# A change to a kernel

A Trainium2 kernel in Tile. Each change is traced through the code before it is run; then its result is given, and at the end why.

## The inputs

From the reference program:

~~~python
D_MODEL = 1024
BATCH = 1
SEQ = 256
DEPTH = 2
GRID_W = 64
ROPE_THETA = 10000.0
EPS = 1e-6
Q_BLOCK = 128
MLA_HEADS = 8
MLA_Q_LORA = 256
MLA_KV_LORA = 128
MLA_NOPE = 64
MLA_ROPE = 32
MLA_V = 64
MLA_QK = MLA_NOPE + MLA_ROPE
GQA_HEADS = 8
GQA_KV_HEADS = 2
GQA_HEAD_DIM = 64
POOL_WINDOWS = (2, 4, 8, 16)
POOL_GROUPS = 4
POOL_GROUP = 128
POOL_WIDTH = POOL_GROUPS * POOL_GROUP
N_BRANCH = 3
MLA_OUT = MLA_HEADS * MLA_V
GQA_OUT = GQA_HEADS * GQA_HEAD_DIM
D_FF = 2816
CONV_W = 3
IN_SIZES = (MLA_Q_LORA, MLA_KV_LORA, MLA_ROPE,
            GQA_HEADS * GQA_HEAD_DIM, GQA_KV_HEADS * GQA_HEAD_DIM, GQA_KV_HEADS * GQA_HEAD_DIM,
            POOL_WIDTH, N_BRANCH * D_MODEL)
IN_WIDTH = (MLA_Q_LORA + MLA_KV_LORA + MLA_ROPE
            + (GQA_HEADS + 2 * GQA_KV_HEADS) * GQA_HEAD_DIM
            + POOL_WIDTH + N_BRANCH * D_MODEL)
PLE_DIM = 256
HEAD_DIM = 64
DIFF_HEADS = 4
DSA_HEADS = 8
IDX_HEADS = 8
IDX_DIM = 64
TOPK_MAX = 256
N_GROUPS = 4
D_EXPERT = 256
def setup_inputs(seed=0):
    out = dict(first_inputs(seed))
    for name, value in second_inputs(seed + 1).items():
        if name != "x":
            out[name + "_2"] = value
    return out
def setup_inputs(seed=0):
    import zlib
    import numpy as np
    out = dict(_drawn_inputs(seed))
    spreads = {}
    factors = {'mla_q_norm_g': 2.944,
     'mla_q_head_g': 2.921,
     'mla_k_head_g': 2.713,
     'gqa_q_head_g': 3.018,
     'gqa_k_head_g': 2.96,
     'ffn_conv_b': 2.801,
     'diff_subln_g_2': 8.0,
     'ln1_g_2': 2.866,
     'ln1_b_2': 2.937,
     'b_route_group_2': 8.0,
     'b_route_expert_2': 8.0,
     'ln2_g_2': 3.539,
     'ln2_b_2': 3.038}
    for name, (base, spread) in spreads.items():
        noise = np.random.default_rng([zlib.crc32(name.encode()), seed]).standard_normal(out[name].shape)
        drawn = base * np.exp(spread * noise) if base else spread * noise
        out[name] = __import__('jax').numpy.asarray(drawn.astype(out[name].dtype))
    for name, factor in factors.items():
        out[name] = (out[name] * factor).astype(out[name].dtype)
    return out
~~~

## The kernel

This version passes the check below. Parts that the changes do not touch are left out, as marked.

~~~python
import math
from contextlib import ExitStack
import numpy as np
import concourse.bass as bass
import concourse.tile as tile
from concourse import mybir
F32 = mybir.dt.float32
F32R = mybir.dt.float32r
I32 = mybir.dt.int32
AF = mybir.ActivationFunctionType
ALU = mybir.AluOpType
AX = mybir.AxisListType
PSUM = bass.MemoryType.PSUM
P = 128
S = 256
D = 1024
DEPTH = 2
DFF = 2816
EPS = 1e-6
LN_EPS = 1e-5
NEG = -1e30
ALPHA = (2 * DEPTH) ** 0.25
CAP = 32
TOPK = 64
# ... lines 25 to 32 stand in the diff
    def __init__(self, net, xf, w_gate, c0, branches, order):
        self.net, self.xf, self.wg, self.c0, self.br, self.order = net, xf, w_gate, c0, branches, order
        self.g, self.m, self.parts = {}, [None, None], None
    def gate(self, b, cb):
        def f():
            net = self.net
            g = self.g[b, cb] = net.big([P, 4, S], name="gate")
            def done(j, ps):
                net.nc.scalar.activation(g[:, 2 * j:2 * j + 2], ps, AF.Tanh, scale=0.5)
            net.proj_feat(self.xf, self.wg, 8, self.c0 + 1024 * b + 512 * cb, done)
        return f
    def add(self, b, cb):
        def f():
            net = self.net
            nc = net.nc
            w, o = self.br[b]
            first, last = b == self.order[0], b == self.order[-1]
            if first:
                self.m[cb] = net.big([P, 4, S], name="m")
            if last and self.parts is None:
                self.parts = net.new_h()
            def done(j, ps):
                g = self.g[b, cb][:, 2 * j:2 * j + 2]
                m = self.m[cb][:, 2 * j:2 * j + 2]
                if first:
                    nc.vector.scalar_tensor_tensor(m, g, 1.0, ps, op0=ALU.add, op1=ALU.mult)
                    return
                u = net.t2([P, 2, S])
                nc.vector.scalar_tensor_tensor(u, g, 1.0, ps, op0=ALU.add, op1=ALU.mult)
                nc.gpsimd.tensor_add(m, m, u)
                if last:
                    hh, ll = (p[:, 4 * cb + 2 * j:4 * cb + 2 * j + 2] for p in self.parts)
                    nc.scalar.activation(hh, m, AF.Copy, scale=0.5)
                    nc.vector.scalar_tensor_tensor(ll, m, 0.5, hh.bitcast(F32), op0=ALU.mult, op1=ALU.subtract)
            net.proj_feat(lambda k: (o[0][:, k], o[1][:, k]), w, 4, 512 * cb, done)
        return f
class Net:
    def __init__(self, ctx, tc, ins, out, ring=6, hl=4, nb4=13, dbg=None):
# ... lines 71 to 77 stand in the diff
        self.b2 = pool("b2", 10)
        self.xp = pool("xp", 1)
        self.tp = pool("tp", 2)
        self.acc = pool("acc", 4, space=PSUM)
        self.w = pool("w", 4, space=PSUM)
        self.n = 0
        self.nsplit = 0
        self.nev = 0
        self.pts = {}
        self.n_ring, self.n_hl = ring, hl
        self.ahead = []
    def nm(self, s):
        self.n += 1
        return f"{s}_{self.n}"
    def big(self, shape, dt=F32, name="b"):
        return self.b4.tile(shape, dt, tag="b4", name=self.nm(name))
    def tmp(self, tag, shape, dt=F32, bufs=None):
        return self.tp.tile(shape, dt, tag=tag, name=self.nm(tag), **({"bufs": bufs} if bufs else {}))
    def t2(self, shape, dt=F32):
        return self.b2.tile(shape, dt, tag="b2", name=self.nm("t2"))
    def pacc(self):
        return self.acc.tile([P, 512], F32, tag="acc", name=self.nm("acc"))
    def pw(self):
        return self.w.tile([P, 512], F32, tag="w", name=self.nm("w"))
    def load_raw(self, src, shape):
        t = self.ring.tile([P, 2048], F32, tag="ring", name=self.nm("ring"))
# ... lines 104 to 112 left out
    def block(self, src):
        w, k0, nk, c0, n = src
        return self.i[w[0]][w[1]][k0 * P:(k0 + nk) * P, c0:c0 + n].rearrange("(k p) f -> p k f", p=P)
    def load_ahead(self, srcs):
        for src in srcs:
            self.ahead.append((src, self.load_raw(self.block(src), src[2::2])))
    def new_parts(self):
        t = self.hl.tile([P, 2, 1024], F32R, tag="HL", name=self.nm("HL"))
        return t[:, 0], t[:, 1]
    def unit(self, src):
# ... lines 123 to 127 left out
        for k in range(0, a, step):
            m = min(step, a - k)
            hv, lv = (t[:, :m * per].rearrange("p (a b) -> p a b", a=m) for t in self.new_parts())
            nc.scalar.copy(hv, v[:, k:k + m])
# ... lines 132 to 136 left out
    def mm3(self, out, a, b, start, stop):
        mm = self.nc.tensor.matmul
        mm(out, a[0], b[0], start=start, stop=False)
        mm(out, a[0], b[1], start=False, stop=False)
        mm(out, a[1], b[0], start=False, stop=stop)
    def proj_tok(self, xs, w, nk, c0, n, done):
        acc = [self.pacc() for _ in range(2)]
        step = min(4, nk)
        for k0 in range(0, nk, step):
            u = self.unit((w, k0, step, c0, n))
            for t in range(2):
                for k in range(step):
                    self.mm3(acc[t][:, :n], xs(k0 + k, t), u[k], k0 + k == 0, k0 + k == nk - 1)
        for t in range(2):
            done(t, acc[t])
    def proj_feat(self, x, w, nk, c0, done):
        n = 2048 // nk
        for c in range(0, 512, n):
            u = self.unit((w, 0, nk, c0 + c, n))
            for j in range(n // 256):
                ps = self.pacc()
                self.feat_pair(ps, x, u, 256 * j)
                done((c + 256 * j) // 256, ps.rearrange("p (a b) -> p a b", a=2))
    def feat_pair(self, ps, x, u, c):
        for f in range(2):
            for k in range(len(u)):
                wt = [part[:, c + f * P:c + (f + 1) * P] for part in u[k]]
                self.mm3(ps[:, f * S:(f + 1) * S], wt, x(k), k == 0, k == len(u) - 1)
    def proj_full(self, xs, srcs, nu, done):
        acc = [[self.pacc() for _ in range(2)] for _ in range(2)]
        for i in range(nu):
            self.full_step(acc, xs, srcs(i), i, nu)
        for t in range(2):
            for c in range(2):
                done(t, c, acc[t][c])
    def full_step(self, acc, xs, src, i, nu):
        u = self.unit(src)
        for t in range(2):
            for c in range(2):
                for k in range(2):
                    wt = [part[:, c * 512:(c + 1) * 512] for part in u[k]]
                    self.mm3(acc[t][c], xs(2 * i + k, t), wt, i == 0 and k == 0, i == nu - 1 and k == 1)
    def to_parts(self, hh, ll, ps, scale=None):
        nc = self.nc
        if scale is None:
            nc.scalar.copy(hh, ps)
            nc.vector.tensor_sub(ll, ps, hh.bitcast(F32))
        else:
            nc.scalar.activation(hh, ps, AF.Identity, scale=scale)
            nc.vector.scalar_tensor_tensor(ll, ps, scale, hh.bitcast(F32), op0=ALU.mult, op1=ALU.subtract)
    def new_h(self):
        h = self.xp.tile([P, 8, S], F32R, tag="hH", name=self.nm("hH"))
        lo = self.xp.tile([P, 8, S], F32R, tag="hL", name=self.nm("hL"))
        return h, lo
    def transpose_x(self, src, gcol=None):
        nc = self.nc
        hh, ll = self.new_h()
        for j in range(4):
            ps = self.pw().rearrange("p (a b) -> p a b", a=2)
            for t in range(2):
                for a in range(2):
                    c = 2 * j + a
                    nc.tensor.transpose(ps[:, a, t * P:(t + 1) * P], src(t)[:, c * P:(c + 1) * P], self.ident)
            if gcol is None:
                self.to_parts(hh[:, 2 * j:2 * j + 2], ll[:, 2 * j:2 * j + 2], ps)
            else:
                for a in range(2):
                    c = 2 * j + a
                    self.to_parts(hh[:, c], ll[:, c], ps[:, a], gcol[:, c:c + 1])
        return hh, ll
    def rms_transpose(self, gcol):
        nc = self.nc
        xn = []
        for t in range(2):
# ... lines 211 to 213 left out
            rs = self.tmp("rs", [P, 1], bufs=4)
# ... lines 215 to 219 left out
    def setup(self):
# ... lines 221 to 226 left out
        self.ident = c[:, C_ID:C_ID + P]
        self.ft = self.cp.tile([P, DEPTH, T_N], F32, name="ft")
        nc.sync.dma_start(self.ft, i["ft"].rearrange("l p n -> p l n"))
        self.ones = self.cp.tile([P, P], F32, name="ones")
# ... lines 231 to 235 left out
        self.nc.sync.dma_start(dst, bass.AP(tensor=src.tensor, offset=src.offset + start, ap=[[0, P], [1, n]]))
# ... lines 237 to 240 left out
    def softmax_T(self, lq, rk, scale, mask=None):
        nc = self.nc
        ps = self.pw()
# ... lines 244 to 247 left out
        mx = self.tmp("mx", [P, 2], bufs=4)
        nm = self.tmp("nm", [P, 2], bufs=4)
# ... lines 250 to 255 left out
        else:
            src = self.t2([P, 512])
            for t in range(2):
                sl = slice(off[t], off[t] + nk[t])
# ... lines 260 to 262 left out
        for t in range(2):
            sl = slice(off[t], off[t] + nk[t])
# ... lines 265 to 267 left out
    def normalise(self, pr, su, causal):
# ... lines 269 to 271 left out
        for t in range(2):
            sl = (slice(0, P) if t == 0 else slice(P, P + S)) if causal else slice(t * S, t * S + S)
# ... lines 274 to 276 left out
        ps = self.pw()
# ... lines 278 to 290 left out
    def rsqrt(self, dst, src, eps):
        nc = self.nc
        nc.gpsimd.tensor_scalar(dst, src, eps, None, op0=ALU.add)
        nc.gpsimd.tensor_tensor(dst, dst, self.half[:, :dst.shape[-1]], op=ALU.pow)
    def evac(self, dst, src):
        self.nev += 1
        if self.nev % 2:
            self.nc.scalar.copy(dst, src)
        else:
            self.nc.vector.tensor_copy(dst, src)
    def pair_out(self, pts, vs, causal, hh, ll):
        nc = self.nc
        ps = self.pw()
# ... lines 304 to 315 left out
        for _, n, i in order:
            seqs[n][i]()
    def first_layer(self, l):
        nc, i = self.nc, self.i
        ft = self.ft[:, l]
# ... lines 321 to 323 left out
        v3 = lambda ap, a: ap.rearrange("p (a b) -> p a b", a=a)
        def tables(cc, ss, n, g, gs):
            t1 = self.tmp(f"T1_{n}", [P, 2, n], bufs=2)
            t2 = self.tmp(f"T2_{n}", [P, 2, n], bufs=2)
# ... lines 328 to 336 left out
        hh, ll = self.rms_transpose(ft[:, T_AN:T_AN + 8])
        xs = lambda k, t: (hh[:, k, t * P:(t + 1) * P], ll[:, k, t * P:(t + 1) * P])
        xf = lambda k: (hh[:, k], ll[:, k])
        def rope(dst, src, tab, t, nh, half, bt, add):
            t1, t2 = tab
# ... lines 342 to 347 left out
        rs = self.tmp("mrs", [P, 2, 3], bufs=1)
# ... lines 349 to 380 left out
        def gqa_q(t, ps):
# ... lines 382 to 392 left out
            tr = self.pw()
# ... lines 394 to 396 left out
        def gqa_kv(t, ps):
# ... lines 398 to 408 left out
            tr = self.pw()
# ... lines 410 to 418 left out
        def head_T(dst, src, t):
            tr = self.pw()
# ... lines 421 to 447 left out
        def up(w, nk, k0, n, fn):
# ... lines 449 to 458 left out
        wp = self.t2([P, 4, P])
        nc.sync.dma_start(wp, i["pool_w"][l].rearrange("g c d -> c g d"))
        def pool_branch():
            po.extend(self.big([P, 4, S], F32R, "po") for _ in range(2))
            pa = self.big([P, 4, 272], name="pa")
            pb = self.big([P, 4, 272], name="pb")
# ... lines 465 to 467 left out
            def done(j, ps):
                self.evac(pa[:, 2 * j:2 * j + 2, 8:264], ps)
            self.proj_feat(xf, w_in, 8, 1184, done)
            add = nc.gpsimd.tensor_add
# ... lines 472 to 527 left out
    def residual(self, mh, ml, w, alpha):
        nc = self.nc
        def done(t, cb, ps):
            xv = self.x[:, t, cb * 512:(cb + 1) * 512]
            if alpha is None:
                nc.vector.tensor_add(xv, xv, ps)
            else:
                nc.vector.scalar_tensor_tensor(xv, xv, alpha, ps, op0=ALU.mult, op1=ALU.add)
        self.proj_full(lambda k, t: (mh[:, k, t * P:(t + 1) * P], ml[:, k, t * P:(t + 1) * P]),
                       lambda u: (w, 2 * u, 2, 0, D), 4, done)
    def ffn(self, l):
        nc, i = self.nc, self.i
        ft = self.ft[:, l]
        hh, ll = self.rms_transpose(ft[:, T_FN:T_FN + 8])
# ... lines 542 to 544 left out
        acc = [[self.pacc() for _ in range(2)] for _ in range(2)]
        parts = {}
        def up(j):
# ... lines 548 to 568 left out
        def down(j):
# ... lines 570 to 577 left out
        for t in range(2):
            for cb in range(2):
                xv = self.x[:, t, cb * 512:(cb + 1) * 512]
                nc.vector.tensor_add(xv, xv, acc[t][cb])
    def dump(self, name, l, t):
        key = f"{name}{l}"
        if key in self.dbg:
            self.nc.sync.dma_start(self.dbg[key], t.bitcast(F32) if t.dtype == F32R else t)
# ... lines 586 to 612 left out
    def second_layer(self, l):
# ... lines 614 to 619 left out
        v3 = lambda ap, a: ap.rearrange("p (a b) -> p a b", a=a)
        hh, ll = self.transpose_x(lambda t: self.x[:, t])
# ... lines 622 to 629 left out
        nc.vector.reduce_sum(lam, prod, axis=AX.X)
# ... lines 631 to 647 left out
        def idx_a(t, ps):
            rope(iq[t][:, :5], v3(ps[:, :320], 5), t, 5)
        def idx_b(t, ps):
            rope(iq[t][:, 5:9], v3(ps[:, :256], 4), t, 4)
            nc.gpsimd.tensor_copy(iq[t][:, 9], iq[t][:, 8])
            nc.vector.tensor_scalar(iw[:, t], ps[:, 256:264], 0.125 * 8 ** -0.5, None, op0=ALU.mult)
            tr, tk = self.pw(), self.pw()
            q = iq[t].rearrange("p h d -> p (h d)")
            for j in range(4):
                nc.tensor.transpose(tr[:, j * P:(j + 1) * P], q[:, j * P:(j + 1) * P], self.ident)
            nc.tensor.transpose(tk[:, :P], q[:, 512:640], self.ident)
            self.evac(iqT[:, :, t * P:(t + 1) * P], v3(tr, 4))
            self.evac(ikT[:, t * P:(t + 1) * P], tk[:, :P])
        mb = self.t2([P, 3 * P])
        score = self.t2([P, 3 * P])
        sls = (slice(0, P), slice(P, 3 * P))
        def idx_scores(t):
            def f():
                n = P * (t + 1)
                sc = score[:, sls[t]]
                for j in range(4):
                    b, hs = 64 * (j % 2), (2 * (j // 2), 2 * (j // 2) + 1)
                    ps = self.pw()[:, :2 * n]
                    for m, h in enumerate(hs):
                        nc.tensor.matmul(ps[:, m * n:(m + 1) * n], iqT[b:b + 64, h, t * P:(t + 1) * P],
                                         ikT[b:b + 64, :n], start=True, stop=True)
                    r = self.t2([P, 512])[:, :2 * n]
                    nc.scalar.activation(r, ps, AF.Relu)
                    for m, h in enumerate(hs):
                        nc.vector.scalar_tensor_tensor(sc, r[:, m * n:(m + 1) * n],
                                                       iw[:, t, 2 * h + j % 2:2 * h + j % 2 + 1],
                                                       cm[:, sls[t]] if j + m == 0 else sc, op0=ALU.mult, op1=ALU.add)
            return f
        def topk(t):
            def f():
                sc, m = score[:, sls[t]], mb[:, sls[t]]
                for n in range(TOPK // 8):
                    m8 = self.tmp("m8", [P, 8], bufs=2)
                    nc.vector.max(m8, sc)
                    nc.vector.match_replace(out=sc, in_to_replace=m8, in_values=sc, imm_value=-3e38)
                nc.vector.tensor_scalar(m, sc, -2e38, NEG, op0=ALU.is_gt, op1=ALU.mult)
# ... lines 689 to 692 left out
        def heads_T(name, c0):
            dst = self.big([P, 4, S], name=name)
            def done(t, ps):
                q = self.t2([P, 8, 64])
                rope(q, v3(ps, 8), t, 8)
                q = q.rearrange("p h d -> p (h d)")
                tr = self.pw()
                for j in range(4):
                    nc.tensor.transpose(tr[:, j * P:(j + 1) * P], q[:, j * P:(j + 1) * P], self.ident)
                self.evac(dst[:, :, t * P:(t + 1) * P], v3(tr, 4))
            self.proj_tok(xs, w_in, 8, c0, 512, done)
            return dst
        def values(name, c0):
            dst = self.big([P, 2, 512], name=name)
            self.proj_tok(xs, w_in, 8, c0, 512, lambda t, ps: self.evac(dst[:, t], ps))
            return dst
        T = {}
        late = lambda fn, name, c0: lambda: T.__setitem__(name, fn(name, c0))
# ... lines 711 to 717 left out
        def alloc(parts, name):
            return lambda: parts.extend(self.big([P, 4, S], F32R, name) for _ in range(2))
        def diff_head(h):
            def f():
                pr, su = [], []
                for b in range(2):
                    p_, s_ = self.softmax_T(lambda t: T["dq"][64 * b:64 * b + 64, h, t * P:(t + 1) * P],
                                            lambda n: T["dk"][64 * b:64 * b + 64, h, :n], 0.125, cm)
                    pr.append(p_)
                    su.append(s_)
                r = self.tmp("r", [P, 2], bufs=4)
                nc.vector.reciprocal(r, su[1])
                nc.vector.scalar_tensor_tensor(r, su[0], nlam, r, op0=ALU.mult, op1=ALU.mult)
                for t in range(2):
                    nc.vector.scalar_tensor_tensor(pr[0][:, sls[t]], pr[1][:, sls[t]], r[:, t:t + 1], pr[0][:, sls[t]],
                                                   op0=ALU.mult, op1=ALU.add)
                pt = self.probs_T(pr[0], True)
                ps = self.pw()
# ... lines 736 to 740 left out
                rs = self.tmp("drs", [P, 2], bufs=2)
                o = self.t2([P, S])
# ... lines 743 to 745 left out
                nc.vector.scalar_tensor_tensor(rs, su[0], 128 * LN_EPS, su[0], op0=ALU.mult, op1=ALU.mult)
                nc.vector.tensor_add(ss, ss, rs)
                nc.gpsimd.tensor_tensor(rs, ss, self.half[:, :2], op=ALU.pow)
                for t in range(2):
                    nc.vector.tensor_scalar(o[:, t * P:(t + 1) * P], ps[:, t * P:(t + 1) * P], rs[:, t:t + 1], None,
                                            op0=ALU.mult)
                tr = self.pw()
                for t in range(2):
                    nc.tensor.transpose(tr[:, t * P:(t + 1) * P], o[:, t * P:(t + 1) * P], self.ident)
                self.to_parts(ya[0][:, h], ya[1][:, h], tr[:, :S], gsub)
# ... lines 756 to 763 left out
                if h % 2:
                    self.pair_out(self.pts, [lambda k, n=n: T["sv"][:, k, 64 * n:64 * n + 64] for n in (h - 1, h)],
                                  True, yb[0][:, j], yb[1][:, j])
            return f
        mg = Merge(self, xf, w_in, 3656, [(("w_branch_diff_2", l), ya), (("w_branch_dsa_2", l), yb)], (0, 1))
        self.weave([alloc(ya, "ya")] + [diff_head(h) for h in range(4)] + [topk(1)],
                   [late(heads_T, "sq", 1536), late(heads_T, "sk", 2048), late(values, "sv", 2560), mg.gate(0, 0)])
        self.weave([alloc(yb, "yb")] + [dsa_head(h) for h in range(8)],
                   [mg.gate(0, 1), mg.add(0, 0), mg.add(0, 1), mg.gate(1, 0), mg.gate(1, 1)])
        mg.add(1, 0)()
# ... lines 774 to 820 stand in the diff
        for t in range(2):
            ps = self.pw()
            for k in range(8):
                nc.tensor.matmul(ps[:, :64], xr[k // 4][:, k % 4, t * P:(t + 1) * P], wr[:, k], start=k == 0,
                                 stop=k == 7)
            nc.vector.tensor_add(g8[:, t, :4], ps[:, :4], rows[:, R_BR:R_BR + 4])
            nc.vector.tensor_add(le[:, t].rearrange("p a b -> p (a b)"), ps[:, 4:36], rows[:, R_BR + 4:R_BR + 36])
        pick = self.tmp("pick", [P, 2, 2, 8], bufs=1)
        nc.gpsimd.memset(pick, 3e38)
        t8 = lambda name: self.tmp(name, [P, 2, 8], bufs=1)
        m8, wk, e8, el, sel, w2 = (t8(n) for n in ("rm8", "rwk", "re8", "rel", "rsel", "rw2"))
        oh = self.tmp("roh", [P, 2, 4], bufs=1)
        sm, den = (self.tmp(n, [P, 2], bufs=1) for n in ("rsm", "rden"))
        pr4 = self.tmp("rp4", [P, 2, 4, 8], bufs=1)
        nmx = self.tmp("rnm", [P, 2, 1], bufs=1)
        def top(src, n, which):
            for t in range(2):
                nc.vector.max(m8[:, t], src[:, t])
            nc.vector.tensor_copy(pick[:, which, :, :n], m8[:, :, :n])
# ... lines 840 to 846 stand in the diff
            nc.scalar.activation(e8[:, t, :4], g8[:, t, :4], AF.Exp, bias=nmx[:, t], accum_out=sm[:, t:t + 1])
        nc.vector.tensor_mul(pr4, le, oh[:, :, :, None].to_broadcast([P, 2, 4, 8]))
# ... lines 849 to 1035 stand in the diff
_LN = ["ln1_g_2", "ln1_b_2", "ln2_g_2", "ln2_b_2"]
def _constants():
    f = np.float32
    c = np.zeros((P, C_N), f)
    p = np.arange(P)
    c[:, C_ID:C_ID + P] = np.eye(P)
    tri = np.where(p[None, :] <= p[:, None], 0.0, NEG).astype(f)
    c[:, C_CM:C_CM + P] = tri
    c[:, C_CM + 2 * P:C_CM + 3 * P] = tri
    c[:, C_TRI:C_TRI + P] = p[:, None] < p[None, :]
    c[:, C_IOTA:C_IOTA + 32] = np.arange(32)
    c[:, C_THR:C_THR + 7] = CAP * np.arange(1, 8)
    t = np.arange(S)
    for cc, cs, rot in ((C_CCM, C_SSM, 32), (C_CCG, C_SSG, 64)):
# ... lines 1050 to 1053 left out
        lay = lambda a: a.reshape(2, P, rot).transpose(1, 0, 2).reshape(P, 2 * rot)
        c[:, cc:cc + 2 * rot] = lay(np.concatenate([co, co], -1))
        c[:, cs:cs + 2 * rot] = lay(np.concatenate([-si, si], -1))
    inv = (f(1.0) / f(500000.0) ** (np.arange(0, 16, 2, dtype=f) / f(16))).astype(f)
    c[:, C_INVF:C_INVF + 16] = np.concatenate([inv, inv])
    for g, w in enumerate((2, 4, 8, 16)):
        n = np.clip(t + w - w // 2, 0, S) - np.clip(t - w // 2, 0, S)
        e = (f(w) / n.astype(f)).astype(f)
        c[:, C_EDGE + 16 * g:C_EDGE + 16 * g + 16] = np.concatenate([e[:8], e[-8:]])[None]
    return c
def _arrays(inputs):
    a = {n: np.ascontiguousarray(inputs[n]) for n in _WEIGHTS + _LN}
    g = {n: np.asarray(v) for n, v in inputs.items()}
    L = DEPTH
    cols = lambda v: v.reshape(L, -1, P).transpose(0, 2, 1)
# ... lines 1069 to 1075 stand in the diff
        [qh, kh, swap(qh[:, 64:]), swap(kh[:, 64:]), gq, gk, swap(gq), swap(gk),
         g["diff_lambda_2"].reshape(L, 256), g["b_route_group_2"], g["b_route_expert_2"]], -1)
    a["wr"] = np.concatenate([g["w_route_group_2"], g["w_route_expert_2"],
                              np.zeros((L, D, 28), g["w_route_group_2"].dtype)], -1)
    a["pT"] = g["p_2"][:, 0].transpose(0, 2, 1)
    a["pos"] = g["positions_2"][0].reshape(2, P).T
    a["const"] = _constants()
    return {n: np.ascontiguousarray(v) for n, v in a.items()}
def program(tc, ins, out, dbg=None):
    with ExitStack() as ctx:
# ... lines 1086 to 1092 left out
def kernel(**inputs):
# ... lines 1094 to 1099 left out
    out = nc.dram_tensor("out_x", (1, S, D), F32, kind="ExternalOutput").ap()
# ... lines 1101 to 1104 left out
~~~

## The check

Each version is built for the chip and then run in the instruction-level simulator with its race detector on. The run must end, and the outputs must be finite and agree with the reference within bounds. A version can fail by a data race, a semaphore race, a deadlock, NaN or inf, wrong values, a read of memory that it has not written, or a refusal by the build. The simulator fills memory that was never written with NaN and refuses most reads of bytes that still belong to an earlier tile. Tile gives a tile its slot at its first write; tiles of one tag take their slots in the order in which the code first writes them, while other ready work may be reordered; a deadlock over slots is found when the kernel is built.

## Change 1, to the kernel above

~~~diff
--- before.py
+++ after.py
@@ -25,8 +25,8 @@
 C_ID, C_CM, C_TRI, C_IOTA, C_THR = 0, 128, 512, 640, 672
 C_CCM, C_SSM, C_CCG, C_SSG, C_INVF, C_EDGE = 680, 744, 808, 936, 1064, 1080
 C_N = 1144
-T_AN, T_FN, T_PS, T_CW, T_CB, T_QN, T_KVN, T_SUB = 0, 8, 16, 20, 152, 196, 198, 199
-T_N = 200
+T_AN, T_FN, T_PS, T_CW, T_CB, T_QN, T_KVN, T_SUB, T_LG, T_LB = 0, 8, 16, 20, 152, 196, 198, 199, 200, 208
+T_N = 216
 R_QH, R_KH, R_QHS, R_KHS, R_GQ, R_GK, R_GQS, R_GKS, R_LAM, R_BR = 0, 96, 192, 224, 256, 320, 384, 448, 512, 768
 R_N = 804
 class Merge:
@@ -71,7 +71,6 @@
         self.tc, self.nc, self.i, self.out, self.dbg = tc, tc.nc, ins, out, dbg or {}
         pool = lambda name, bufs, **k: ctx.enter_context(tc.tile_pool(name=name, bufs=bufs, **k))
         self.cp = pool("cp", 1)
-        self.dram = pool("kept", 1, space=bass.MemoryType.DRAM)
         self.ring = pool("ring", ring)
         self.hl = pool("hl", hl)
         self.b4 = pool("b4", nb4)
@@ -774,47 +773,54 @@
         mg.add(1, 1)()
         self.residual(*mg.parts, ("w_out_2", l), ALPHA)
         self.dump("sr", l, self.x)
-        self.layer_norm(*self.norm_rows(l, "ln1"))
-        self.dump("s1", l, self.x)
-        nxt = [(("w_in_2", l + 1), k0, 4, c0, n) for c0, n in ((3072, 320), (3392, 264), (0, 512)) for k0 in (0, 4)]
+        nxt = [(("w_in_2", l + 1), k0, 4, c0, n) for c0, n in ((3072, 320), (3392, 264), (0, 512)) for k0 in (0, 4)][:5]
         ln = self.experts(l, rows, lambda: self.load_ahead(nxt) if l + 1 < DEPTH else None)
         self.layer_norm(*ln)
     def norm_rows(self, l, name):
-        if name == "ln1":
-            g, b = self.big([P, D], name="lng"), self.big([P, D], name="lnb")
-        else:
-            g, b = (self.xp.tile([P, D], F32, tag=t, name=self.nm("ln")) for t in ("hH", "hL"))
+        t = self.ring.tile([P, 2, D], F32, tag="ring", name=self.nm("ln"))
+        g, b = t[:, 0], t[:, 1]
         self.bcast_row(g, self.i[f"{name}_g_2"], l * D, D)
         self.bcast_row(b, self.i[f"{name}_b_2"], l * D, D)
         return g, b
+    def moments(self, t):
+        nc = self.nc
+        st = self.tmp("st", [P, 2, 6], bufs=2)
+        mv = self.tmp("mv", [P, 2], bufs=2)
+        rs = self.tmp("lrs", [P, 1], bufs=2)
+        for n in range(2):
+            nc.vector.bn_stats(st[:, n], self.x[:, t, n * 512:(n + 1) * 512])
+        nc.vector.bn_aggr(mv, st.rearrange("p a b -> p (a b)"))
+        self.rsqrt(rs, mv[:, 1:2], LN_EPS)
+        return mv[:, 0:1], rs
     def layer_norm(self, g, b):
         nc = self.nc
         for t in range(2):
             x = self.x[:, t]
-            st = self.tmp("st", [P, 2, 6], bufs=2)
-            mv = self.tmp("mv", [P, 2], bufs=2)
-            rs = self.tmp("lrs", [P, 1], bufs=2)
-            for n in range(2):
-                nc.vector.bn_stats(st[:, n], x[:, n * 512:(n + 1) * 512])
-            nc.vector.bn_aggr(mv, st.rearrange("p a b -> p (a b)"))
-            self.rsqrt(rs, mv[:, 1:2], LN_EPS)
-            nc.vector.scalar_tensor_tensor(x, x, mv[:, 0:1], g, op0=ALU.subtract, op1=ALU.mult)
+            mu, rs = self.moments(t)
+            nc.vector.scalar_tensor_tensor(x, x, mu, g, op0=ALU.subtract, op1=ALU.mult)
             nc.vector.scalar_tensor_tensor(x, x, rs, b, op0=ALU.mult, op1=ALU.add)
     def experts(self, l, rows, ahead):
         nc, i = self.nc, self.i
         c = self.c
         v3 = lambda ap, a: ap.rearrange("p (a b) -> p a b", a=a)
+        ft = self.ft[:, l]
+        gain = lambda k: (ft[:, T_LG + k:T_LG + k + 1], ft[:, T_LB + k:T_LB + k + 1])
         wr = self.t2([P, 8, 64])
-        nc.sync.dma_start(wr, i["wr"][l].rearrange("(k p) f -> p k f", p=P))
-        x = self.x
+        nc.sync.dma_start(wr, i["wr"][l].rearrange("(p c) f -> p c f", p=P))
+        g1, b1 = self.norm_rows(l, "ln1")
+        z = [self.big([P, 8, P], name="z") for _ in range(2)]
+        for t in range(2):
+            mu, rs = self.moments(t)
+            nc.vector.tensor_scalar(z[t], self.x[:, t].rearrange("q (p c) -> q c p", c=8), mu, rs, op0=ALU.subtract,
+                                    op1=ALU.mult)
         xr = [self.big([P, 4, S], name="xr") for _ in range(2)]
         for j in range(4):
             ps = self.pw()
-            for t in range(2):
-                for a in range(2):
-                    k = 2 * j + a
-                    nc.tensor.transpose(ps[:, a * S + t * P:a * S + (t + 1) * P], x[:, t, k * P:(k + 1) * P], self.ident)
-            self.evac(xr[j // 2][:, 2 * (j % 2):2 * (j % 2) + 2], v3(ps, 2))
+            for a in range(2):
+                for t in range(2):
+                    nc.tensor.transpose(ps[:, a * S + t * P:a * S + (t + 1) * P], z[t][:, 2 * j + a], self.ident)
+            for a in range(2):
+                self.affine(xr[j // 2][:, 2 * (j % 2) + a], ps[:, a * S:(a + 1) * S], *gain(2 * j + a))
         g8 = self.tmp("g8", [P, 2, 8], bufs=1)
         le = self.tmp("le", [P, 2, 4, 8], bufs=1)
         nc.gpsimd.memset(g8, NEG)
@@ -840,7 +846,7 @@
             for t in range(2):
                 nc.vector.match_replace(out=wk[:, t], in_to_replace=pick[:, which, t], in_values=src[:, t],
                                         imm_value=-3e38)
-            nc.vector.tensor_scalar(nmx, m8[:, :, :1], -1.0, None, op0=ALU.mult)
+            nc.gpsimd.tensor_scalar(nmx, m8[:, :, :1], -1.0, None, op0=ALU.mult)
         top(g8, 1, 0)
         nc.vector.tensor_scalar(oh, wk[:, :, :4], -2e38, None, op0=ALU.is_lt)
         for t in range(2):
@@ -849,187 +855,184 @@
         nc.vector.reduce_sum(el, pr4.rearrange("p t g e -> p t e g"), axis=AX.X)
         top(el, 2, 1)
         nc.vector.tensor_scalar(sel, wk, -2e38, None, op0=ALU.is_lt)
-        for t in range(2):
-            nc.scalar.activation(e8[:, t], el[:, t], AF.Exp, bias=nmx[:, t])
-        nc.vector.tensor_mul(w2, sel, e8)
-        nc.vector.reduce_sum(den, w2, axis=AX.X)
-        nc.vector.tensor_mul(den, den, sm)
-        nc.vector.reciprocal(den, den)
-        nc.vector.tensor_mul(w2, w2, den[:, :, None].to_broadcast([P, 2, 8]))
-        comb = self.tmp("comb", [P, 2, 32], bufs=1)
         mask = self.tmp("mask", [P, 2, 32], bufs=1)
         for t in range(2):
-            ohb = oh[:, t, :, None].to_broadcast([P, 4, 8])
-            nc.vector.tensor_mul(v3(mask[:, t], 4), ohb, sel[:, t, None, :].to_broadcast([P, 4, 8]))
-            nc.gpsimd.tensor_mul(v3(comb[:, t], 4), ohb, w2[:, t, None, :].to_broadcast([P, 4, 8]))
+            nc.vector.tensor_mul(v3(mask[:, t], 4), oh[:, t, :, None].to_broadcast([P, 4, 8]),
+                                 sel[:, t, None, :].to_broadcast([P, 4, 8]))
         ps = self.pw()
         mm = mask.rearrange("p t e -> p (t e)")
         nc.tensor.matmul(ps[:, :64], c[:, C_TRI:C_TRI + P], mm, start=True, stop=True)
         nc.tensor.matmul(ps[:, 64:128], self.ones, mm, start=True, stop=True)
-        cnt = self.tmp("cnt", [P, 4, 32], bufs=1)
-        nc.vector.tensor_copy(cnt, v3(ps[:, :128], 4))
         place = self.tmp("place", [P, 2, 32], bufs=1)
+        cnt = self.tmp("cnt", [P, 2, 32], bufs=1)
         nc.vector.tensor_scalar(place, mask, -1e4, 1e4, op0=ALU.mult, op1=ALU.add)
-        nc.vector.tensor_add(place, place, cnt[:, :2])
-        nc.vector.tensor_add(place[:, 1], place[:, 1], cnt[:, 2])
-        nc.gpsimd.tensor_add(cnt[:, 2], cnt[:, 2], cnt[:, 3])
+        nc.vector.tensor_add(place, place, v3(ps[:, :64], 2))
+        nc.vector.tensor_copy(cnt, v3(ps[:, 64:128], 2))
+        nc.vector.tensor_add(place[:, 1], place[:, 1], cnt[:, 0])
+        oneh = self.one_hots(place)
+        comb = self.tmp("comb", [P, 2, 32], bufs=1)
+        for t in range(2):
+            nc.scalar.activation(e8[:, t], el[:, t], AF.Exp, bias=nmx[:, t])
+        nc.gpsimd.tensor_mul(w2, sel, e8)
+        nc.vector.reduce_sum(den, w2, axis=AX.X)
+        nc.vector.tensor_mul(den, den, sm)
+        nc.vector.reciprocal(den, den)
+        nc.gpsimd.tensor_mul(w2, w2, den[:, :, None].to_broadcast([P, 2, 8]))
+        for t in range(2):
+            nc.gpsimd.tensor_mul(v3(comb[:, t], 4), oh[:, t, :, None].to_broadcast([P, 4, 8]),
+                                 w2[:, t, None, :].to_broadcast([P, 4, 8]))
+        nc.gpsimd.tensor_add(cnt[:, 0], cnt[:, 0], cnt[:, 1])
         mx = self.tmp("emx", [P, 1], bufs=1)
-        nc.vector.reduce_max(mx, cnt[:, 2], axis=AX.X)
+        nc.vector.reduce_max(mx, cnt[:, 0], axis=AX.X)
         over = self.tmp("over", [P, 7], bufs=1)
         nc.vector.tensor_scalar(over, c[:, C_THR:C_THR + 7], mx, None, op0=ALU.is_lt)
         nc.vector.reduce_sum(mx, over, axis=AX.X)
         more = self.tmp("more", [P, 1], I32, bufs=1)
         nc.vector.tensor_copy(more, mx)
-        kept = self.dram.tile([P, 2, D], F32, tag="kept", name=self.nm("kept"))
-        nc.sync.dma_start(kept, x)
-        xg, st, cs = self.slots(self.token_parts(x), place, comb)
-        self.embed(l, xr)
-        self.expert_pass(l, xg, st, cs)
+        for t in range(2):
+            x = self.x[:, t]
+            nc.vector.scalar_tensor_tensor(v3(x, P), z[t].rearrange("q c p -> q p c"), ALPHA, v3(g1, P), op0=ALU.mult,
+                                           op1=ALU.mult)
+            nc.vector.scalar_tensor_tensor(x, b1, ALPHA, x, op0=ALU.mult, op1=ALU.add)
+        slot = 0
+        def weights(src):
+            nonlocal slot
+            n = slot % (self.n_ring + self.n_hl + 2) - self.n_ring
+            slot += 1
+            if n < 0:
+                t = self.ring.tile([P, 2, D], F32, tag="ring", name=self.nm("we"))
+            elif n < self.n_hl:
+                t = self.hl.tile([P, 2, D], F32, tag="HL", name=self.nm("we"))
+            else:
+                t = self.xp.tile([P, 2, D], F32, tag=("hH", "hL")[n - self.n_hl], name=self.nm("we"))
+            nc.sync.dma_start(t, src)
+            return t
+        def spare(src):
+            t = self.hl.tile([P, 2, D], F32, tag="HL", name=self.nm("we"))
+            nc.sync.dma_start(t, src)
+            return t
+        self.expert_pass(l, z, oneh, comb, gain, weights, self.embed(l, xr, weights))
         ln = self.norm_rows(l, "ln2")
         ahead()
         n = nc.values_load(more[0:1, 0:1], min_val=0, max_val=7)
         with self.tc.If(n > 0):
             with self.tc.For_i(0, n, 1):
                 nc.vector.tensor_scalar(place, place, -float(CAP), None, op0=ALU.add)
-                again = self.hl.tile([P, 2, D], F32, tag="HL", name=self.nm("again"))
-                nc.sync.dma_start(again, kept)
-                xg, st, cs = self.slots(self.token_parts(again), place, comb)
-                self.expert_pass(l, xg, st, cs, spare=True)
+                self.expert_pass(l, z, self.one_hots(place), comb, gain, spare)
         return ln
-    def token_parts(self, x):
-        nc = self.nc
-        xe = []
-        for t in range(2):
-            h, lo = (v.rearrange("q (c p) -> q c p", c=8) for v in self.new_parts())
-            src = x[:, t].rearrange("q (p c) -> q c p", c=8)
-            nc.scalar.copy(h, src)
-            nc.vector.tensor_sub(lo, src, h.bitcast(F32))
-            xe.append((h, lo))
-        return xe
-    def slots(self, xe, place, comb):
-        nc = self.nc
-        c = self.c
-        oneh, sw = [], []
-        for t in range(2):
-            s = self.big([P, 32, CAP], F32R, "oneh")
-            nc.vector.tensor_tensor(s, c[:, None, C_IOTA:C_IOTA + CAP].to_broadcast([P, 32, CAP]),
-                                    place[:, t, :, None].to_broadcast([P, 32, CAP]), op=ALU.is_equal)
-            oneh.append(s.rearrange("p e c -> p (e c)"))
-            w = self.big([P, 32, CAP], name="sw")
-            nc.gpsimd.tensor_mul(w, s.bitcast(F32), comb[:, t, :, None].to_broadcast([P, 32, CAP]))
-            sw.append(w.rearrange("p e c -> p (e c)"))
-        xg = []
-        for k in range(8):
-            g = self.big([P, 32 * CAP], name="xg")
-            for hf in range(2):
+    def affine(self, dst, src, scale, offset):
+        self.nev += 1
+        if self.nev % 2:
+            self.nc.scalar.activation(dst, src, AF.Identity, scale=scale, bias=offset)
+        else:
+            self.nc.vector.tensor_scalar(dst, src, scale, offset, op0=ALU.mult, op1=ALU.add)
+    def one_hots(self, place):
+        out = []
+        for t in range(2):
+            s = self.big([P, 32, CAP], name="oneh")
+            self.nc.vector.tensor_tensor(s, self.c[:, None, C_IOTA:C_IOTA + CAP].to_broadcast([P, 32, CAP]),
+                                         place[:, t, :, None].to_broadcast([P, 32, CAP]), op=ALU.is_equal)
+            out.append(s)
+        return out
+    def expert_pass(self, l, z, oneh, comb, gain, weights, after_first=None):
+        nc = self.nc
+        mm = nc.tensor.matmul
+        flat = lambda ap: ap.rearrange("p a b -> p (a b)")
+        def gather(pair):
+            out = []
+            for j in range(4):
+                if j % 2 == 0:
+                    out.append(self.big([P, 4, S], name="xg"))
                 ps = self.pw()
-                for t in range(2):
-                    for j in range(2):
-                        nc.tensor.matmul(ps, xe[t][j][:, k], oneh[t][:, hf * 512:(hf + 1) * 512], start=t + j == 0,
-                                         stop=t + j == 2)
-                self.evac(g[:, hf * 512:(hf + 1) * 512], ps)
-            xg.append(g)
-        st = []
-        for j in range(2):
-            s = self.big([P, 4, S], F32R, "st")
-            for a in range(2):
-                ps = self.pw()
-                for b in range(2):
-                    g = 4 * j + 2 * a + b
+                for a in range(2):
+                    k = 2 * j + a
                     for t in range(2):
-                        nc.tensor.transpose(ps[:, b * S + t * P:b * S + (t + 1) * P],
-                                            oneh[t][:, g * P:(g + 1) * P].bitcast(F32), self.ident)
-                self.evac(s[:, 2 * a:2 * a + 2], ps.rearrange("p (a b) -> p a b", a=2))
-            st.append(s)
-        cs = self.tmp("cs", [P, 8], bufs=2)
-        ps = self.pw()
-        for g in range(8):
-            for t in range(2):
-                nc.tensor.matmul(ps[:, g:g + 1], sw[t][:, g * P:(g + 1) * P], self.ones[:, :1], start=t == 0,
-                                 stop=t == 1)
-        nc.vector.tensor_copy(cs, ps[:, :8])
-        return xg, st, cs
-    def expert_loads(self, l, spare):
-        i = self.i
-        n = 0
-        def raw(w, e):
-            nonlocal n
-            ring = not spare and n % (self.n_ring + self.n_hl) < self.n_ring
-            p, tag = (self.ring, "ring") if ring else (self.hl, "HL")
-            n += 1
-            t = p.tile([P, 2048], F32, tag=tag, name=self.nm("we"))
-            self.nc.sync.dma_start(t, w[l, e // 8, e % 8].rearrange("(p c) f -> p (c f)", p=P))
-            return t
-        for g in range(8):
-            for w in ("gate", "up", "down"):
-                for e in range(4):
-                    yield raw(i[f"w_exp_{w}_2"], 4 * g + e)
-    def expert_pass(self, l, xg, st, cs, spare=False):
-        nc = self.nc
-        loads = self.expert_loads(l, spare)
-        mm = nc.tensor.matmul
+                        mm(ps[:, a * S:(a + 1) * S], z[t][:, k], flat(oneh[t])[:, pair * S:(pair + 1) * S],
+                           start=t == 0, stop=t == 1)
+                for a in range(2):
+                    self.affine(out[-1][:, 2 * (j % 2) + a], ps[:, a * S:(a + 1) * S], *gain(2 * j + a))
+            return out
+        xg = gather(0)
+        sw = []
+        for t in range(2):
+            s = self.big([P, 32, CAP], name="sw")
+            nc.gpsimd.tensor_mul(s, oneh[t], comb[:, t, :, None].to_broadcast([P, 32, CAP]))
+            sw.append(flat(s))
+        if after_first is not None:
+            after_first()
+        src = lambda w, e: self.i[f"w_exp_{w}_2"][l, e // 8, e % 8].rearrange("(p c) f -> p (c f)", p=P)
+        nxt = None
         for g in range(8):
             ps = self.pacc()
-            for m in range(2):
-                wt = [next(loads) for _ in range(4)]
+            h0 = (g % 2) * P
+            for m, w in enumerate(("gate", "up")):
+                wt = [flat(weights(src(w, 4 * g + e).rearrange("p (a b) -> p a b", a=2))) for e in range(4)]
                 for k in range(8):
                     for e in range(4):
-                        q = slice(32 * e, 32 * e + 32)
-                        mm(ps[q, m * S:(m + 1) * S], xg[k][:, g * P + 32 * e:g * P + 32 * e + 32], wt[e][:, k * S:(k + 1) * S],
+                        mm(ps[32 * e:32 * e + 32, m * S:(m + 1) * S],
+                           xg[k // 4][:, k % 4, h0 + 32 * e:h0 + 32 * e + 32], wt[e][:, k * S:(k + 1) * S],
                            start=k == 0, stop=k == 7, tile_position=(0, 32 * e))
             sil = self.t2([P, S])
             hid = self.t2([P, 2, P])
             nc.scalar.activation(sil, ps[:, :S], AF.Silu)
-            nc.vector.scalar_tensor_tensor(hid, sil.rearrange("s (p c) -> s c p", c=2), cs[:, g:g + 1],
-                                           ps[:, S:].rearrange("s (p c) -> s c p", c=2), op0=ALU.mult, op1=ALU.mult)
+            nc.vector.tensor_mul(hid, sil.rearrange("s (p c) -> s c p", c=2),
+                                 ps[:, S:].rearrange("s (p c) -> s c p", c=2))
             tr = self.pw()
             for j in range(2):
                 nc.tensor.transpose(tr[:, j * P:(j + 1) * P], hid[:, j], self.ident)
-            hT = self.t2([P, S])
-            self.evac(hT, tr[:, :S])
-            wd = [next(loads) for _ in range(4)]
-            yh, yl = self.big([P, D], F32R, "yh"), self.big([P, D], F32R, "yl")
+            for t in range(2):
+                nc.tensor.transpose(tr[:, S + t * P:S + (t + 1) * P], sw[t][:, g * P:(g + 1) * P], self.ident)
+            hs = self.t2([P, 512])
+            self.evac(hs, tr)
+            wd = [weights(src("down", 4 * g + e).rearrange("p (a b) -> p a b", a=2)) for e in range(4)]
+            y = self.big([P, D], name="y")
             for n in range(2):
                 pd = self.pacc()
+                sl = slice(n * 512, (n + 1) * 512)
                 for j in range(2):
                     for e in range(4):
-                        q = slice(32 * e, 32 * e + 32)
-                        mm(pd[q], hT[:, j * P + 32 * e:j * P + 32 * e + 32], wd[e][:, j * D + n * 512:j * D + (n + 1) * 512],
+                        mm(pd[32 * e:32 * e + 32], hs[:, j * P + 32 * e:j * P + 32 * e + 32], wd[e][:, j, sl],
                            start=j == 0, stop=j == 1, tile_position=(0, 32 * e))
-                sl = slice(n * 512, (n + 1) * 512)
-                self.to_parts(yh[:, sl], yl[:, sl], pd)
+                self.evac(y[:, sl], pd)
+            if g % 2 == 0 and g < 6:
+                nxt = gather(g // 2 + 1)
+            elif g % 2:
+                xg = nxt
             for t in range(2):
                 for n in range(2):
                     sl = slice(n * 512, (n + 1) * 512)
                     pb = self.pw()
-                    sg = st[g // 4][:, g % 4, t * P:(t + 1) * P]
-                    mm(pb, sg, yh[:, sl], start=True, stop=False)
-                    mm(pb, sg, yl[:, sl], start=False, stop=True)
+                    mm(pb, hs[:, S + t * P:S + (t + 1) * P], y[:, sl], start=True, stop=True)
                     nc.vector.tensor_add(self.x[:, t, sl], self.x[:, t, sl], pb)
-    def embed(self, l, xr):
+    def embed(self, l, xr, weights):
         nc, i = self.nc, self.i
-        hh, ll = self.new_h()
-        for j in range(2):
-            sl = slice(4 * j, 4 * j + 4)
-            nc.scalar.copy(hh[:, sl], xr[j])
-            nc.vector.tensor_sub(ll[:, sl], xr[j], hh[:, sl].bitcast(F32))
-        p0, ph, pl = self.t2([P, 2, S]), self.t2([P, 2, S], F32R), self.t2([P, 2, S], F32R)
-        nc.sync.dma_start(p0, i["pT"][l].rearrange("(k p) t -> p k t", p=P))
-        nc.scalar.copy(ph, p0)
-        nc.vector.tensor_sub(pl, p0, ph.bitcast(F32))
-        tg = [self.big([P, D], name="tg") for _ in range(2)]
-        def gate(t, n, ps):
-            v = tg[t][:, n * 512:(n + 1) * 512]
-            nc.scalar.activation(v, ps, AF.Tanh, scale=0.5)
-            nc.gpsimd.tensor_scalar(v, v, 0.5, 0.5, op0=ALU.mult, op1=ALU.add)
-        def done(t, n, ps):
-            sl = slice(n * 512, (n + 1) * 512)
-            v, xv = tg[t][:, sl], self.x[:, t, sl]
-            nc.vector.tensor_mul(v, v, ps)
-            nc.vector.scalar_tensor_tensor(xv, xv, ALPHA, v, op0=ALU.mult, op1=ALU.add)
-        tok = lambda a, b: lambda k, t: (a[:, k, t * P:(t + 1) * P], b[:, k, t * P:(t + 1) * P])
-        self.proj_full(tok(hh, ll), lambda u: (("w_ple_gate_2", l), 2 * u, 2, 0, D), 4, gate)
-        self.proj_full(tok(ph, pl), lambda u: (("w_ple_2", l), 0, 2, 0, D), 1, done)
+        pT = self.t2([P, 2, S])
+        nc.sync.dma_start(pT, i["pT"][l].rearrange("(p c) t -> p c t", p=P))
+        wg = [weights(i["w_ple_gate_2"][l].rearrange("(p c) f -> p c f", p=P)[:, 2 * n:2 * n + 2]) for n in range(4)]
+        wp = weights(i["w_ple_2"][l].rearrange("(p c) f -> p c f", p=P))
+        def products():
+            tg = [self.big([P, D], name="tg") for _ in range(2)]
+            def product(lhs, ws, done):
+                acc = [[self.pacc() for _ in range(2)] for _ in range(2)]
+                for k in range(2 * len(ws)):
+                    for t in range(2):
+                        for n in range(2):
+                            nc.tensor.matmul(acc[t][n], lhs(k)[:, t * P:(t + 1) * P],
+                                             ws[k // 2][:, k % 2, n * 512:(n + 1) * 512], start=k == 0,
+                                             stop=k == 2 * len(ws) - 1)
+                for t in range(2):
+                    for n in range(2):
+                        sl = slice(n * 512, (n + 1) * 512)
+                        done(tg[t][:, sl], self.x[:, t, sl], acc[t][n])
+            def gate(v, x, ps):
+                nc.scalar.activation(v, ps, AF.Tanh, scale=0.5)
+                nc.gpsimd.tensor_scalar(v, v, 0.5, 0.5, op0=ALU.mult, op1=ALU.add)
+            def add(v, x, ps):
+                nc.vector.tensor_mul(v, v, ps)
+                nc.gpsimd.tensor_add(x, x, v)
+            product(lambda k: xr[k // 4][:, k % 4], wg, gate)
+            product(lambda k: pT[:, k], [wp], add)
+        return products
 _WEIGHTS = ["x", "w_in", "mla_w_uq", "mla_w_ukv", "pool_w", "w_branch_mla", "w_branch_gqa", "w_branch_pool", "w_out",
             "ffn_w_up", "ffn_w_down", "w_in_2", "w_branch_diff_2", "w_branch_dsa_2", "w_out_2", "w_exp_gate_2",
             "w_exp_up_2", "w_exp_down_2", "w_ple_2", "w_ple_gate_2"]
@@ -1069,7 +1072,8 @@
     a["ft"] = np.concatenate(
         [cols(g["attn_norm_g"]), cols(g["ffn_norm_g"]), cols(g["pool_scale"]),
          cols(g["ffn_conv_w"].reshape(L, -1)), cols(g["ffn_conv_b"]), cols(g["mla_q_norm_g"]),
-         cols(g["mla_kv_norm_g"]), cols(g["diff_subln_g_2"])], -1)
+         cols(g["mla_kv_norm_g"]), cols(g["diff_subln_g_2"]),
+         g["ln1_g_2"].reshape(L, P, 8), g["ln1_b_2"].reshape(L, P, 8)], -1)
     swap = lambda v: np.concatenate([v[:, v.shape[1] // 2:], v[:, :v.shape[1] // 2]], -1)
     qh, kh, gq, gk = g["mla_q_head_g"], g["mla_k_head_g"], g["gqa_q_head_g"], g["gqa_k_head_g"]
     a["rows"] = np.concatenate(
~~~

### Trace

1. The hunks, in order.
 - `T_LG`, `T_LB` add sixteen columns to `ft`, `T_N = 216`.
 - DRAM pool `kept` goes.
 - The ln1 pass before `experts` goes and `nxt` is cut to five. `norm_rows` takes one ring tile [P,2,D]. `moments` is split out.
 - `experts` builds `z` (two b4 tiles) and makes `xr` by transpose plus `affine`. `wr` is read as `(p c) f`.
 - `nmx` moves to gpsimd. `cnt` shrinks to [P,2,32], and `e8`, `w2`, `comb` are computed later.
 - `x` is rebuilt from `z`. `weights` rotates ring, HL, hH/hL. `spare` uses HL.
 - `token_parts`, `slots`, `expert_loads` go. `one_hots`, `gather` and a new `embed` arrive, and `hs` carries the transposed routing weights.
 - `_arrays` appends ln1 gain and offset.

2. Columns of `ft`. `T_SUB` is 199 with one column (a gain of 128), so 200 to 207 hold the gain and 208 to 215 the offset. `reshape(L, P, 8)` puts feature 8p+c at partition p, column c. `z[t]` is `"q (p c) -> q c p"` with c=8, so `z[t][:, c]` holds features 8p+c. Its transpose puts feature 8p+c on partition p, where `gain(c)` sits. The layouts of `wr`, `w_ple_gate_2` and the expert gate/up weights are all `(p c)` with eight c, hence the same order. `pT` and `w_ple_2` both use `(p c)` with two c. The down weights use c=2 and `hid` uses `"s (p c) -> s c p", c=2`. Contractions agree.

3. Rebuilding x. Is the residual still ALPHA times the norm? `z.rearrange("q c p -> q p c")` is [P,128,8], matching `v3(x, P)` and `v3(g1, P)`. It gives ALPHA·z·g1, then `b1 * ALPHA + x`. The old embed multiplied x by ALPHA itself. The new `add` only does `x + v`, so the factor is applied once. The sole readers of the old x are `moments` and the writes of `z`, earlier in code. Tile orders the overwrite after them. Later norm input comes from `z`, not x, so dropping `kept` leaves no reader behind.

4. Routing order. `nmx` is rewritten by `top(el, 2, 1)`. The moved `e8` exponent wants precisely that value, and `el` is not modified because `match_replace` writes `wk`. `sm` was already accumulated. `place` adds `ps[:, :64]`, and then `place[:, 1]` adds `cnt[:, 0]`, the tile 0 total. Only afterwards does gpsimd turn `cnt[:, 0]` into the sum of both tiles. That write after read is on tracked tiles. The gpsimd operands `nmx`, `m8`, `sel`, `e8`, `w2`, `den`, `cnt`, `x`, `tg` are SBUF, and the Trainium skill's PSUM page forbids that engine PSUM only.

5. `gather`. For j=0, a=0: t=0 starts columns 0:256, t=1 stops. Then a=1 starts columns 256:512 of the same bank. The start clears bits of the whole bank, yet a=0 is already complete and, as the Trainium skill's PSUM page states, data is kept. No open group is hit. j=3, a=1 writes k=7 into `out[1][:, 3]`. Pair 0 serves g=0,1; pair 1 is made at g=0 and adopted at the end of g=1; pairs 2 and 3 come at g=2 and g=4; g=7 re-adopts pair 3 harmlessly. `h0` picks the half. Correct indices.

6. Bank conflict question: `affine` alternates ScalarE and VectorE over the two halves of one bank. Unsynchronised, that would collide, since even reads of disjoint columns do. But `ps` is one Tile tensor, and Tile serializes accesses by two engines to the same bank within a tensor. Closed.

7. Empty slots. A slot with no token gathers z=0, so `affine` makes it the offset b. It yields a finite hidden value. Its column in `sw` is zero, since `sw = oneh * comb`, so the last matmul adds zero. The old `cs` scale is replaced by this weight inside the combine: `hs[:, S + t*P:...]` is [slot, token], the lhsT for `y` [slot, D]. The weight is applied once. `hs` is fully written: 256 columns of `hid` transposes and 256 of `sw`, all of `tr` before `evac`.

8. Expert products. Each quadrant e starts at k=0, and m=1 restarts the quadrant's bits only after m=0 stopped. For `pd`, j=0 starts and j=1 stops per quadrant. `xg` slices have M=32 and `tile_position=(0, 32e)` matches output partition 32e.

9. Ring slots: 6 by default. ln1 holds one. `slot` 0 to 3 take `wg`, 4 takes `wp`; slot 5 (n=-1) is the sixth weight tile and the seventh ring tile. Could it block for ever? It waits for ln1 or a weight; ln1's last readers are the x updates, written earlier and needing no later load. Slots 6 to 9 go to HL, 10 and 11 to hH and hL, 12 returns to ring, where `wg` is released by `products`, which runs before any expert matmul. hH/hL last held `mg.parts`, read by `residual`, already past. Tile sizes match: 2048 words each.
   The last trip, g=7, frees everything by its own matmuls.

10. After the pass: `norm_rows(l, "ln2")` takes one ring tile and `ahead` five, total six. The passing code held six ahead at this point, so the ring has at least six. The loop uses HL only through `spare`, four at a time: gate, up, down each wait for the preceding four. `layer_norm(*ln)` then frees ln2 before the next layer's sixth load. The five kept entries are the prefix of the old list; how `unit` matches them is in lines left out.

11. b4 slots, 13 by default. Peak: z 2, xr 2, oneh 2, xg 2, sw 2, tg 2 = 12, with `y` 13. The next gather waits on `tg` and `xr`, both finished by `products`. Later: z 2, oneh 2, sw 2, xg 2, y 1, nxt 2 = 11. In the dynamic loop only z is carried; oneh, sw, xg, nxt, y fit. t2 holds `wr`, `pT`, `sil`, `hid`, `hs`, few of ten, none over 512 words.

12. PSUM: `product` takes four `acc` banks, drains each, then the second product takes them again; `w` rotates one or two. No accumulator outlives its `done`. Space: `ft` grows 128 bytes, `cnt` shrinks 256 bytes, `cs` goes.

13. Loop correctness. `place` drops by 32 each trip, new `oneh` selects ranks 32 to 63 on the first trip and the next 32 on each later one, `comb` and `z` are unchanged, and x accumulates. `n` still comes from `more`, counted from the summed `cnt[:, 0]`.

14. Precision. Former split-F32R products of router gate and embedding become plain F32 matmuls, and the gathers use F32 operands with one-hot columns, so no reduced-precision path appears. Routing sees z·g+b instead of ((x−mu)·g)·rs+b, a rounding-level change; a flipped choice is possible only at near ties.

15. Weighing: no certain fault stands. The riskiest access is slot 5's reuse of the ln1 ring tile, closed by the x updates written before `weights` is called. Residual risk is the unseen `unit` and routing ties. The forecast is a pass.

Verdict before the run: it passes the check (chance of passing: 86 in 100).

### Result

The version passed the check.

## Why change 1 passed

A near version deadlocked:

~~~text
DeadlockException: Deadlock detected!
Tile oneh_1851_12282 (needed by I-12268, BassTileConditionalBlock from kernel.py::917) is waiting for a slot of tag 'b4' of pool 'b4' (bufs=13); only 4 of that tag's slots are held (by lnb_1844_12239, lng_1843_12238, z_1569_10828, z_1570_10829), but this control-flow block can't start until as many are free as its body uses.
Tile ring_2147_13861 (needed by I-13862, InstDMACopy from kernel.py::104) is waiting for a slot of tag 'ring' of pool 'ring' (bufs=6); all of that tag's slots are held by ring_1845_12242, ring_1846_12244, ring_1847_12246, ring_1848_12248, ring_1849_12250, ring_1850_12252.
[cut]
~~~

From that version to this one:

~~~diff
--- before.py
+++ after.py
@@ -774,9 +774,10 @@
         self.residual(*mg.parts, ("w_out_2", l), ALPHA)
         self.dump("sr", l, self.x)
-        nxt = [(("w_in_2", l + 1), k0, 4, c0, n) for c0, n in ((3072, 320), (3392, 264), (0, 512)) for k0 in (0, 4)]
+        nxt = [(("w_in_2", l + 1), k0, 4, c0, n) for c0, n in ((3072, 320), (3392, 264), (0, 512)) for k0 in (0, 4)][:5]
         ln = self.experts(l, rows, lambda: self.load_ahead(nxt) if l + 1 < DEPTH else None)
         self.layer_norm(*ln)
     def norm_rows(self, l, name):
-        g, b = self.big([P, D], name="lng"), self.big([P, D], name="lnb")
+        t = self.ring.tile([P, 2, D], F32, tag="ring", name=self.nm("ln"))
+        g, b = t[:, 0], t[:, 1]
         self.bcast_row(g, self.i[f"{name}_g_2"], l * D, D)
         self.bcast_row(b, self.i[f"{name}_b_2"], l * D, D)
~~~

The tightest place is tag `b4` at `with self.tc.If(n > 0):`. The deciding rule comes from the message: the block "can't start until as many are free as its body uses". `b4` has 13 slots.

In the near version ln2's gain and offset were `self.big` tiles. They are read only by `self.layer_norm(*ln)`, after the block, so they stay held across it. With the two `z` tiles, which the body itself reads, four slots were held and nine were free. The build refused, so the body counts for at least ten. The differing lines leave the body alone.

Here `t = self.ring.tile([P, 2, D], F32, tag="ring", ...)` puts both rows in one ring tile. Of those four only the two `z` tiles remain, which leaves eleven free, and the build accepted it. The body therefore counts for ten or eleven; which is not printed.

With `[:5]` the ring's count fits: one ln2 tile plus five loads ahead make six, and the message gives `bufs=6`. No run with six loads beside ln2 is shown, so whether the cut was necessary stays open. The message's second wait, `ring_2147_13861`, is likely downstream: the held loads feed the next layer, which follows the block.

The kernel before the change kept ln2 in `hH` and `hL`, outside `b4`.

On a chip. No chip run of this version is shown, and a pass in the simulator leaves that open.

The trace in hindsight. Step 11 decided it with "only z is carried", and step 10 with one ln2 tile plus five loads. Step 11 never applied the block rule: its 11 leaves nine for the body, yet the near run shows nine free slots were too few.

Step 3 is false in "Later norm input comes from `z`, not x": `layer_norm` for ln2 reads `self.x[:, t]`; the gathers read `z`.

Step 14 is false in "split-F32R products of router gate": the router matmul took F32 `xr` and `wr` before and after; the split products were the embedding and its gate, with the split gather and combine.

The result settles step 14's doubt about near ties for the checked inputs. Step 10 left `unit`'s matching unseen. The message confirms the 6 and 13 that steps 9 and 11 took as defaults.

To carry over. When a tile read after a runtime `If` moves between pools, count the slots held across the block in each tag and compare the rest with the body's whole need, then recount the pool that receives the tile.
